# A change to a kernel

A Trainium2 kernel in raw Bass. Each change is traced through the code before it is run; then its result is given, and at the end why.

## The inputs

From the reference program:

~~~python
D_MODEL = 1024
BATCH = 1
SEQ = 256
DEPTH = 2
D_RNN = D_MODEL
RG_HEADS = 4
RG_BLOCK = D_RNN // RG_HEADS
RG_CONV_WIDTH = 4
RG_C = 8.0
D_CONV = D_MODEL
CONV_KERNEL = 31
D_FF = D_MODEL * 7 // 2
N_EXPERTS = 8
TOP_K = 2
D_FF_EXPERT = D_MODEL * 7 // 2
RMS_EPS = 1e-6
LN_EPS = 1e-5
kernel_name = "hybrid_rglru_conformer_moe_trunk"
_drawn_inputs = setup_inputs
def setup_inputs(seed: int = 0) -> dict:
    key = jax.random.key(seed)
    ks = jax.random.split(key, 32)
    f32 = jnp.float32
    n_even = (DEPTH + 1) // 2
    n_odd = DEPTH // 2
    def nrm(k, shape, fan_in):
        return jax.random.normal(k, shape, f32) * (fan_in ** -0.5)
    def small(k, shape, scale=0.02):
        return jax.random.normal(k, shape, f32) * scale
    u = jax.random.uniform(ks[11], (n_even, D_RNN), f32, minval=0.9, maxval=0.999)
    rec_lambda = jnp.log(u) - jnp.log1p(-u)
    return {
        "x": jax.random.normal(ks[0], (BATCH, SEQ, D_MODEL), f32),
        "norm_mix": 1.0 + small(ks[1], (DEPTH, D_MODEL)),
        "norm_ffn": 1.0 + small(ks[2], (DEPTH, D_MODEL)),
        "norm_out": 1.0 + small(ks[3], (D_MODEL,)),
        "rec_w_in": nrm(ks[4], (n_even, D_MODEL, 2 * D_RNN), D_MODEL),
        "rec_conv_w": nrm(ks[5], (n_even, RG_CONV_WIDTH, D_RNN), RG_CONV_WIDTH),
        "rec_conv_b": small(ks[6], (n_even, D_RNN)),
        "rec_gate_a_w": nrm(ks[7], (n_even, RG_HEADS, RG_BLOCK, RG_BLOCK), RG_BLOCK),
        "rec_gate_a_b": small(ks[8], (n_even, RG_HEADS, RG_BLOCK)),
        "rec_gate_x_w": nrm(ks[9], (n_even, RG_HEADS, RG_BLOCK, RG_BLOCK), RG_BLOCK),
        "rec_gate_x_b": small(ks[10], (n_even, RG_HEADS, RG_BLOCK)),
        "rec_lambda": rec_lambda,
        "rec_w_out": nrm(ks[12], (n_even, D_RNN, D_MODEL), D_RNN),
        "ffn_w_gate_up": nrm(ks[13], (n_even, D_MODEL, 2 * D_FF), D_MODEL),
        "ffn_w_down": nrm(ks[14], (n_even, D_FF, D_MODEL), D_FF),
        "cnv_w_pw1": nrm(ks[15], (n_odd, D_MODEL, 2 * D_CONV), D_MODEL),
        "cnv_b_pw1": small(ks[16], (n_odd, 2 * D_CONV)),
        "cnv_dw_w": nrm(ks[17], (n_odd, CONV_KERNEL, D_CONV), CONV_KERNEL),
        "cnv_dw_b": small(ks[18], (n_odd, D_CONV)),
        "cnv_ln_g": 1.0 + small(ks[19], (n_odd, D_CONV)),
        "cnv_ln_b": small(ks[20], (n_odd, D_CONV)),
        "cnv_w_pw2": nrm(ks[21], (n_odd, D_CONV, D_MODEL), D_CONV),
        "cnv_b_pw2": small(ks[22], (n_odd, D_MODEL)),
        "moe_router": nrm(ks[23], (n_odd, D_MODEL, N_EXPERTS), D_MODEL),
        "moe_w_gate_up": nrm(ks[24], (n_odd, N_EXPERTS, D_MODEL, 2 * D_FF_EXPERT), D_MODEL),
        "moe_w_down": nrm(ks[25], (n_odd, N_EXPERTS, D_FF_EXPERT, D_MODEL), D_FF_EXPERT),
    }
def setup_inputs(seed=0):
    import zlib
    import numpy as np
    out = dict(_drawn_inputs(seed))
    spreads = {}
    factors = {'norm_out': 27.07,
     'rec_gate_a_b': 8.0,
     'rec_gate_x_b': 8.0,
     'cnv_ln_b': 2.967,
     'cnv_b_pw1': 3.46,
     'cnv_dw_b': 2.718,
     'cnv_ln_g': 2.818}
    for name, (base, spread) in spreads.items():
        noise = np.random.default_rng([zlib.crc32(name.encode()), seed]).standard_normal(out[name].shape)
        drawn = base * np.exp(spread * noise) if base else spread * noise
        out[name] = __import__('jax').numpy.asarray(drawn.astype(out[name].dtype))
    for name, factor in factors.items():
        out[name] = (out[name] * factor).astype(out[name].dtype)
    return out
~~~

## The kernel

This version passes the check below. Parts that the changes do not touch are left out, as marked.

~~~python
import concourse.bass as bass
from concourse import mybir
from contextlib import ExitStack
F32 = mybir.dt.float32
F32R = mybir.dt.float32r
I32 = mybir.dt.int32
ACT = mybir.ActivationFunctionType
ALU = mybir.AluOpType
AX = mybir.AxisListType
P = 128
D = 1024
SEQ = 256
TT = SEQ // P
KT = D // P
FF = D * 7 // 2
NC = 512
NB = FF // NC
HEADS = 4
NE = 8
REC_TAPS = 4
DW_TAPS = 31
RMS_EPS = 1e-6
LN_EPS = 1e-5
RAW = 6
PARTS = 3
UNIT = 2048
BLOCK_UNITS = 6
EXPERT_UNITS = NB * BLOCK_UNITS
V_MIX, V_FFN, V_CW, V_CB, V_GA, V_GX, V_LAM = 0, 2, 4, 8, 9, 10, 11
V_PW, V_DW, V_DWB, V_LNG, V_LNB = 12, 14, 45, 46, 47
NV = 48
U_IN = 0
U_GATES = 6
U_Y1 = 8
U_OUT = 10
U_FFN = 14
U_PW1 = U_FFN + EXPERT_UNITS
U_PW2 = U_PW1 + 8
U_MOE = U_PW2 + 4
N_UNITS = U_MOE + NE * EXPERT_UNITS
TURN_BANKS = ((0, 1, 2, 3), (0, 2, 1, 3), (4, 6, 5, 7))
LAST_BANKS = (6, 0)
PE_TAPS = 14
def build(nc, A, out):
    ctx = ExitStack()
    with ctx:
        def sem(name):
            return ctx.enter_context(nc.semaphore(name))
        def sb(name, shape, dt=F32, stack=ctx):
            return stack.enter_context(nc.sbuf_tensor(name, shape, dt))
# ... lines 51 to 54 left out
        ident = sb("ident", [P, P])
# ... lines 56 to 61 left out
        xt_hi = sb("xt_hi", [P, KT, SEQ], F32R)
# ... lines 63 to 79 left out
            sil = sb("sil", [P, TT, NC], F32, s)
# ... lines 81 to 125 left out
        ps = ctx.enter_context(nc.psum_tensor("ps", [P, 8, NC], F32))
        unit_landed = [sem(f"unit_landed{i}") for i in range(RAW)]
        hi_ready, lo_ready, units_used = sem("hi_ready"), sem("lo_ready"), sem("units_used")
# ... lines 129 to 159 left out
        m_sil, m_hid, m_t, m_hthi, m_htlo = (sem(n) for n in (
            "m_sil", "m_hid", "m_t", "m_hthi", "m_htlo"))
# ... lines 162 to 165 left out
        def tile4(ap):
            return ap.rearrange("(k p) n -> p k n", p=P)
        def slot4(t, s):
            return t[:, s, :].rearrange("p (k n) -> p k n", k=4)
        def half(mat, kh, col):
            return tile4(mat[kh * NC:(kh + 1) * NC, col:col + NC])
# ... lines 172 to 187 left out
            def load(base, src, rounds=0):
                slot_n = base % RAW
                if base >= RAW:
                    sp_.wait_ge(lo_ready, base - (RAW - 1) + RAW * rounds)
                dst = raw[:, slot_n, :].rearrange("p (k n) -> p k n", k=src.shape[1])
                sp_.dma_start(dst, src).then_inc(unit_landed[slot_n], 16)
            for n, src in enumerate(rec_units):
                load(n, src)
            def ffn_gate_up(side, kh, j):
                return tile4(ffn_gu[kh * NC:(kh + 1) * NC, bass.ds(side * FF + NC * j, NC)])
            def ffn_down(j, c):
                return tile4(ffn_dn[bass.ds(NC * j, NC), c * NC:(c + 1) * NC])
# ... lines 200 to 208 left out
            def gate_up(e, j, k):
                col = (k // 2) * FF
                return moe_gu[bass.ds(e, 1), (k % 2) * NC:(k % 2 + 1) * NC, bass.ds(col + NC * j, NC)].rearrange(
                    "e (k p) n -> p (e k) n", p=P)
            def down(s, c):
                return tile4(moe_dn[bass.ds(s * NC, NC), c * NC:(c + 1) * NC])
            def expert_step(e, j, first):
                s = NB * e + j
                for k in range(BLOCK_UNITS):
                    load(first - 2 + k, gate_up(e, j, k) if k < 4 else down(s - 1, k - 4), s)
            def expert_weights(first):
                for k in range(4):
                    load(first + k, gate_up(0, 0, k))
                with sp_.Fori(1, NB) as j:
                    expert_step(0, j, first)
                with sp_.Fori(1, NE) as e:
                    with sp_.Fori(0, NB) as j:
                        expert_step(e, j, first)
                for c in range(2):
                    load(first + NE * EXPERT_UNITS - 2 + c, down(NE * NB - 1, c))
# ... lines 229 to 239 left out
        def _(pool):
            nc.gpsimd.memset(ident[:], 0.0).then_inc(pool_step, 1)
            pool.wait_ge(pool_step, 1)
            nc.gpsimd.affine_select(out=ident[:], in_=ident[:], compare_op=ALU.not_equal, fill=1.0, base=0,
# ... lines 244 to 246 left out
            def root_of_var(n):
                pool.wait_ge(var_ready, n + 1)
                nc.gpsimd.tensor_tensor(rstd[:], var[:], mhalf[:], ALU.pow).then_inc(rstd_ready, 1)
# ... lines 250 to 266 left out
            nc.gpsimd.iota(iota[:], [[1, 2 * P]], base=0, channel_multiplier=0,
                           allow_small_or_imprecise_dtypes=True).then_inc(consts, 1)
            pool.wait_ge(pool_step, 3)
            nc.gpsimd.affine_select(out=earlier[:], in_=earlier[:], compare_op=ALU.is_ge, fill=0.0, base=-1,
# ... lines 271 to 275 left out
        def _(act):
# ... lines 277 to 279 left out
            def link(ins):
                steps[0] += 1
                ins.then_inc(act_step, 1)
                act.wait_ge(act_step, steps[0])
            def split_hi(base, rounds=0):
                slot_n, part = base % RAW, base % PARTS
                act.wait_ge(unit_landed[slot_n], 16 * (base // RAW + 1) + 16 * rounds)
                if base >= PARTS:
                    act.wait_ge(units_used, base - (PARTS - 1) + RAW * rounds)
                nc.scalar.activation(w_hi[:, part, :], raw[:, slot_n, :], ACT.Copy).then_inc(hi_ready, 1)
            def half_squares(c, keep):
                for t in range(TT):
                    s = slice(c * NC, (c + 1) * NC)
                    nc.scalar.activation(keep[:, t, s], res[:, t, s], ACT.Square, scale=D ** -0.5,
                                         accum_out=ss[:, c, t:t + 1]).then_inc(squares, 1)
            def norm_square(n, keep):
                for c in range(2):
                    if n:
                        act.wait_ge(res_ready, 2 * (n - 1) + c + 1)
                    elif c == 0:
                        act.wait_ge(x_landed, 32)
                    half_squares(c, keep)
            def norm_hi(n, vrow):
                act.wait_ge(colv_ready, 1)
                for k in range(KT):
                    act.wait_ge(norm_t, 4 * n + k // 2 + 1)
                    nc.scalar.activation(xt_hi[:, k, :], ps[:, TURN_BANKS[n][k // 2], (k % 2) * SEQ:(k % 2 + 1) * SEQ], ACT.Copy,
                                         scale=colv[:, k, vrow:vrow + 1]).then_inc(xt_hi_ready, 1)
# ... lines 308 to 314 left out
            def x_evac(g):
                act.wait_ge(units_used, 2 * g + 2)
                b = 4 - 4 * g
                nc.scalar.activation(xpad[:, 4 * g:4 * g + 4, REC_TAPS - 1:], ps[:, b:b + 4, 0:SEQ], ACT.Copy).then_inc(x_out, 1)
            def xc_round(g):
                act.wait_ge(conv_done, g + 1)
                nc.scalar.activation(xc_hi[:, 4 * g:4 * g + 4, :], xc[:, 4 * g:4 * g + 4, :], ACT.Copy).then_inc(xc_hi_r, 1)
            def y_evac(g, used):
                act.wait_ge(units_used, used)
                b = 4 - 4 * g
                nc.scalar.activation(yb[:, 4 * g:4 * g + 4, :], ps[:, b:b + 4, 0:SEQ], ACT.Gelu_apprx_tanh).then_inc(y_out, 1)
            def gate_evac(g, dst, bank, vrow, ready):
                for k in range(4 * g, 4 * g + 4):
                    nc.scalar.activation(dst[:, k, :], ps[:, bank + k // 2, (k % 2) * SEQ:(k % 2 + 1) * SEQ], ACT.Sigmoid,
                                         bias=colv[:, k, vrow:vrow + 1]).then_inc(ready, 1)
# ... lines 330 to 369 left out
            def silu_gates(j, gate_done):
                act.wait_ge(units_used, gate_done)
                for t in range(TT):
                    nc.scalar.activation(sil[:, t, :], ps[:, 2 * t, :], ACT.Silu, scale=rstd[:, t:t + 1]).then_inc(f_sil, 1)
            def round_hidden(j):
                for t in range(TT):
                    act.wait_ge(f_t, TT * j + t + 1)
                    nc.scalar.activation(ht_hi[:, t, :, :], ps[:, 2 * t + 1, :].rearrange("p (q n) -> p q n", q=4),
                                         ACT.Copy).then_inc(f_hthi, 1)
# ... lines 379 to 445 left out
            def expert_pass(p, first):
                n0, s0 = p * NE, p * NE * NB
                y0, a0 = p * (NE + 1), p * TT * (NE + 1)
                def tokens_in(n, between=None):
                    if not isinstance(n, int) or n > 0:
                        act.wait_ge(units_used, RAW * (NB * n - 1) + first + 2)
                    for h in range(2):
                        if h and between is not None:
                            split_hi(between)
                        act.wait_ge(gathered, 2 * n + h + 1 + 2 * p * (NE + 1))
                        nc.scalar.activation(xe_hi[:, 4 * h:4 * h + 4, :].rearrange("p k n -> p (k n)"),
                                             ps[:, 6 + h, :], ACT.Copy).then_inc(xe_hi_r, 1)
                def silu(s, gate_done):
                    act.wait_ge(units_used, gate_done)
                    if not isinstance(s, int):
                        act.wait_ge(m_hid, s0 + s)
                    nc.scalar.activation(sil[:, 0, :], ps[:, 0, :], ACT.Silu).then_inc(m_sil, 1)
                def round_hidden(s):
                    act.wait_ge(m_t, s0 + 1 + s)
                    nc.scalar.activation(ht_hi[:, 0, :, :].rearrange("p q n -> p (q n)"), ps[:, 2, :],
                                         ACT.Copy).then_inc(m_hthi, 1)
                def round_output(e, used):
                    act.wait_ge(units_used, used)
                    nc.scalar.activation(ye_hi[:, :], ps[:, 4:6, :].rearrange("p b n -> p (b n)"), ACT.Copy).then_inc(ye_hi_r, 1)
                def keep_place(e, scattered_before):
                    if scattered_before is not None:
                        act.wait_ge(scattered, scattered_before)
                    act.wait_ge(pick_t, e + 1 + p * (NE + 1))
                    nc.scalar.activation(place_e[:, :, :].rearrange("p t n -> p (t n)"), ps[:, 3, 0:TT * P],
                                         ACT.Copy).then_inc(place_r, 1)
                def step(e, j, output_of_last=False):
                    s = NB * e + j
                    for k in (0, 1):
                        split_hi(first - 2 + k, s)
                    if output_of_last:
                        round_output(e - 1, first - 2 + RAW * s)
                    for k in (2, 3):
                        split_hi(first - 2 + k, s)
                    silu(s, first + RAW * s)
                    round_hidden(s - 1)
                    for k in (4, 5):
                        split_hi(first - 2 + k, s)
                split_hi(first), split_hi(first + 1)
                tokens_in(0, between=first + 2)
                split_hi(first + 3)
                silu(0, first + 2)
                with act.Fori(1, 2) as j:
                    step(0, j)
                keep_place(0, None)
                with act.Fori(2, NB) as j:
                    step(0, j)
                tokens_in(1)
                with act.Fori(1, NE) as e:
                    step(e, 0)
                    step(e, 1, output_of_last=True)
                    keep_place(e, a0 + TT * e)
                    with act.Fori(2, NB) as j:
                        step(e, j)
                    tokens_in(e + 1)
                last = first + NE * EXPERT_UNITS - 2
# ... lines 506 to 513 left out
            crowd = act.value_load(most[0:1, 0:1], min_val=0, max_val=SEQ)
            with act.If(crowd > P):
                expert_pass(1, N_UNITS)
            act.wait_ge(moe_over, 1)
# ... lines 518 to 521 left out
        def _(dve):
            steps = [0]
            def link(ins):
                steps[0] += 1
                ins.then_inc(dve_step, 1)
                dve.wait_ge(dve_step, steps[0])
            def split_lo(base, rounds=0):
                slot_n, part = base % RAW, base % PARTS
                dve.wait_ge(hi_ready, base + 1 + RAW * rounds)
                nc.vector.tensor_tensor(w_lo[:, part, :], raw[:, slot_n, :], w_hi[:, part, :].bitcast(F32),
                                        ALU.subtract).then_inc(lo_ready, 1)
            def mean_square(n):
                dve.wait_ge(squares, 2 * TT * (n + 1))
                nc.vector.scalar_tensor_tensor(out=var[:], in0=ss[:, 0, :], scalar=RMS_EPS, in1=ss[:, 1, :],
                                               op0=ALU.add, op1=ALU.add).then_inc(var_ready, 1)
            def norm_scale(n, keep):
                mean_square(n)
                dve.wait_ge(rstd_ready, n + 1)
                for c in range(2):
                    s = slice(c * NC, (c + 1) * NC)
                    for t in range(TT):
                        ins = nc.vector.tensor_scalar(keep[:, t, s], res[:, t, s], rstd[:, t:t + 1], None, ALU.mult)
                    ins.then_inc(normed_ready, 1)
            def norm_lo(n, vrow):
                for k in range(KT):
                    dve.wait_ge(xt_hi_ready, KT * n + (k | 1) + 1)
                    nc.vector.scalar_tensor_tensor(
                        out=xt_lo[:, k, :], in0=ps[:, TURN_BANKS[n][k // 2], (k % 2) * SEQ:(k % 2 + 1) * SEQ],
                        scalar=colv[:, k, vrow:vrow + 1], in1=xt_hi[:, k, :].bitcast(F32),
                        op0=ALU.mult, op1=ALU.subtract).then_inc(xt_lo_ready, 1)
# ... lines 552 to 578 left out
            def xc_rest(g):
                dve.wait_ge(xc_hi_r, g + 1)
                s = slice(4 * g, 4 * g + 4)
                nc.vector.tensor_tensor(xc_lo[:, s, :], xc[:, s, :], xc_hi[:, s, :].bitcast(F32), ALU.subtract).then_inc(xc_lo_r, 1)
# ... lines 583 to 623 left out
            split_lo(13), split_lo(14), split_lo(15)
            def add_residual(used, bank):
                for c in range(2):
                    dve.wait_ge(units_used, used - 1 + c)
                    for t in range(TT):
                        s = slice(c * NC, (c + 1) * NC)
                        ins = nc.vector.tensor_tensor(res[:, t, s], res[:, t, s], ps[:, bank + 2 * t + c, :], ALU.add)
                    ins.then_inc(res_ready, 1)
# ... lines 632 to 639 left out
            def hidden_block(j, up_done):
                dve.wait_ge(units_used, up_done)
                for t in range(TT):
                    dve.wait_ge(f_sil, TT * j + t + 1)
                    nc.vector.scalar_tensor_tensor(out=hid[:, t, :], in0=ps[:, 2 * t + 1, :], scalar=rstd[:, t:t + 1],
                                                   in1=sil[:, t, :], op0=ALU.mult, op1=ALU.mult).then_inc(f_hid, 1)
            def rest_hidden(j):
                for t in range(TT):
                    dve.wait_ge(f_hthi, TT * j + t + 1)
                    nc.vector.tensor_tensor(ht_lo[:, t, :, :].rearrange("p q n -> p (q n)"), ps[:, 2 * t + 1, :],
                                            ht_hi[:, t, :, :].bitcast(F32).rearrange("p q n -> p (q n)"),
                                            ALU.subtract).then_inc(f_htlo, 1)
# ... lines 652 to 671 left out
            def glu(g):
                dve.wait_ge(units_used, U_PW1 + 4 * g + 4)
                for i in range(4):
                    k = 4 * g + i
                    dve.wait_ge(c_sig, k + 1)
                    nc.vector.scalar_tensor_tensor(
                        out=upad[:, k, DW_TAPS - 1:], in0=ps[:, 4 + i, 0:SEQ],
                        scalar=colv[:, k, V_PW:V_PW + 1], in1=sig[:, i, :], op0=ALU.add, op1=ALU.mult).then_inc(c_u, 1)
            def taps(g, count):
                for tap in count:
                    for k in range(4 * g, 4 * g + 4):
                        src = upad[:, k, tap:tap + SEQ]
                        w = colv[:, k, V_DW + tap:V_DW + tap + 1]
                        if tap == DW_TAPS - 1:
                            ins = nc.vector.tensor_scalar(dw[:, k, :], src, w, colv[:, k, V_DWB:V_DWB + 1], ALU.mult, ALU.add)
                        else:
                            ins = nc.vector.scalar_tensor_tensor(out=dw[:, k, :], in0=src, scalar=w, in1=dw[:, k, :],
                                                                 op0=ALU.mult, op1=ALU.add)
                    link(ins)
            def join_taps(g):
                for k in range(4 * g, 4 * g + 4):
                    dve.wait_ge(diag_used, (k + 1) * PE_TAPS)
                    nc.vector.tensor_tensor(dw[:, k, :], dw[:, k, :], ps[:, k % 4, 0:SEQ], ALU.add).then_inc(dw_done, 1)
# ... lines 695 to 747 left out
            def rest_tokens(t):
                dve.wait_ge(xs_hi_r, t + 1)
                nc.vector.tensor_tensor(xs_lo[:, t, :], normed_f[:, t, :], xs_hi[:, t, :].bitcast(F32), ALU.subtract).then_inc(xs_lo_r, 1)
# ... lines 751 to 780 left out
            def softmax():
                dve.wait_ge(exp_l, 1)
                dve.wait_ge(ranked, 1)
                link(nc.vector.tensor_tensor(gate[:, :, :], gate[:, :, :], chosen[:, :, :], ALU.mult))
                link(nc.vector.tensor_reduce(small[:, 2:2 + TT], gate[:, :, :], AX.X, ALU.add))
                link(nc.vector.reciprocal(small[:, 4:4 + TT], small[:, 2:2 + TT]))
                link(nc.vector.tensor_tensor(gate[:, :, :], gate[:, :, :],
                                             small[:, 4:4 + TT].unsqueeze(2).broadcast_to([P, TT, NE]), ALU.mult))
                link(nc.vector.tensor_reduce(small[:, 6:7], ps[:, 2, 0:NE], AX.X, ALU.max))
                nc.vector.tensor_copy(most[:, :], small[:, 6:7]).then_inc(most_r, 1)
            def expert_pass(p, first):
                n0, s0 = p * NE, p * NE * NB
                y0, a0 = p * (NE + 1), p * TT * (NE + 1)
                def make_pick(n):
                    if not isinstance(n, int):
                        dve.wait_ge(pick_t, n + p * (NE + 1))
                    for t in range(TT):
                        ins = nc.vector.tensor_scalar(pick[:, t, :], iota[:, p * P:(p + 1) * P],
                                                      slot[:, t, bass.ds(n, 1)], None, ALU.is_equal)
                    ins.then_inc(pick_r, 1)
                def tokens_in(n, between=None):
                    for h in range(2):
                        if h and between is not None:
                            split_lo(between)
                        dve.wait_ge(xe_hi_r, 2 * n + h + 1 + 2 * p * (NE + 1))
                        nc.vector.tensor_tensor(xe_lo[:, 4 * h:4 * h + 4, :].rearrange("p k n -> p (k n)"), ps[:, 6 + h, :],
                                                xe_hi[:, 4 * h:4 * h + 4, :].bitcast(F32).rearrange("p k n -> p (k n)"),
                                                ALU.subtract).then_inc(xe_lo_r, 1)
                def hidden(s, up_done):
                    dve.wait_ge(m_sil, s0 + 1 + s)
                    dve.wait_ge(units_used, up_done)
                    nc.vector.tensor_tensor(hid[:, 0, :], sil[:, 0, :], ps[:, 1, :], ALU.mult).then_inc(m_hid, 1)
                def rest_hidden(s):
                    dve.wait_ge(m_hthi, s0 + 1 + s)
                    nc.vector.tensor_tensor(ht_lo[:, 0, :, :].rearrange("p q n -> p (q n)"), ps[:, 2, :],
                                            ht_hi[:, 0, :, :].bitcast(F32).rearrange("p q n -> p (q n)"),
                                            ALU.subtract).then_inc(m_htlo, 1)
                def rest_output(e):
                    dve.wait_ge(ye_hi_r, y0 + 1 + e)
                    nc.vector.tensor_tensor(ye_lo[:, :], ps[:, 4:6, :].rearrange("p b n -> p (b n)"), ye_hi[:, :].bitcast(F32),
                                            ALU.subtract).then_inc(ye_lo_r, 1)
                def add_output(e, t):
                    dve.wait_ge(scattered, a0 + TT * e + t + 1)
                    nc.vector.scalar_tensor_tensor(
                        out=res[:, t, :], in0=ps[:, 6:8, :].rearrange("p b n -> p (b n)"),
                        scalar=gate[:, t, bass.ds(e, 1)], in1=res[:, t, :], op0=ALU.mult, op1=ALU.add).then_inc(added, 1)
                def step(e, j, output_of_last=False):
                    s = NB * e + j
                    for k in (0, 1):
                        split_lo(first - 2 + k, s)
                    if output_of_last:
                        rest_output(e - 1)
                    split_lo(first, s)
                    if output_of_last:
                        add_output(e - 1, 0)
                    split_lo(first + 1, s)
                    rest_hidden(s - 1)
                    for k in (4, 5):
                        split_lo(first - 2 + k, s)
                    hidden(s, first + 2 + RAW * s)
                    if output_of_last:
                        add_output(e - 1, 1)
                make_pick(0)
                if p == 0:
                    softmax()
                split_lo(first)
                tokens_in(0, between=first + 1)
                split_lo(first + 2), split_lo(first + 3)
                hidden(0, first + 4)
                with dve.Fori(1, 2) as j:
                    step(0, j)
                with dve.Fori(1, 2) as n:
                    make_pick(n)
                with dve.Fori(2, NB) as j:
                    step(0, j)
                tokens_in(1)
                with dve.Fori(1, NE) as e:
                    step(e, 0)
                    step(e, 1, output_of_last=True)
                    make_pick(e + 1)
                    with dve.Fori(2, NB) as j:
                        step(e, j)
                    tokens_in(e + 1)
                last = first + NE * EXPERT_UNITS - 2
# ... lines 865 to 880 left out
            crowd = dve.value_load(most[0:1, 0:1], min_val=0, max_val=SEQ)
            with dve.If(crowd > P):
                expert_pass(1, N_UNITS)
            nc.vector.memset(small[:, 7:8], 0.0).then_inc(moe_over, 1)
# ... lines 885 to 891 left out
        def _(pe):
            def passes(dst, stat, mov, start, stop, loose=False):
                (sh, sl), (mh, ml) = stat, mov
                nc.tensor.matmul(dst, sh, ml, start=start, stop=False, skip_group_check=loose)
                nc.tensor.matmul(dst, sl, mh, start=False, stop=False, skip_group_check=loose)
                return nc.tensor.matmul(dst, sh, mh, start=False, stop=stop, skip_group_check=loose)
            def turn_tokens(src, ready, count, banks, done):
                for k in range(KT):
                    if k % 4 == 0:
                        pe.wait_ge(ready, count + k // 4 + 1)
                    for t in range(TT):
                        c = (k % 2) * SEQ + t * P
                        ins = nc.tensor.transpose(ps[:, banks[k // 2], c:c + P], src[:, t, k * P:(k + 1) * P], ident[:])
                    if k % 2:
                        ins.then_inc(done, 1)
            def channel_major(u0, banks, xt, fresh=None):
                for kh in range(2):
                    if fresh is not None:
                        pe.wait_ge(xt_lo_ready, fresh + 4 * (kh + 1))
                    u = u0 + kh
                    pe.wait_ge(lo_ready, u + 1)
                    q = u % PARTS
                    for nt in range(4):
                        for k in range(4):
                            c = slice(k * NC + nt * P, k * NC + nt * P + P)
                            ins = passes(ps[:, banks + nt, 0:SEQ], (w_hi[:, q, c], w_lo[:, q, c]),
                                         (xt[0][:, 4 * kh + k, :], xt[1][:, 4 * kh + k, :]),
                                         start=(kh == 0 and k == 0), stop=(kh == 1 and k == 3))
                    ins.then_inc(units_used, 1)
            def token_major(u0, zt, bank, ready):
                for kh in range(2):
                    pe.wait_ge(ready, kh + 1)
                    for c in range(2):
                        u = u0 + 2 * kh + c
                        pe.wait_ge(lo_ready, u + 1)
                        q = u % PARTS
                        for t in range(TT):
                            for k in range(4):
                                s = slice(t * P, (t + 1) * P)
                                ins = passes(ps[:, bank + 2 * t + c, :], (zt[0][:, 4 * kh + k, s], zt[1][:, 4 * kh + k, s]),
                                             (w_hi[:, q, k * NC:(k + 1) * NC], w_lo[:, q, k * NC:(k + 1) * NC]),
                                             start=(kh == 0 and k == 0), stop=(kh == 1 and k == 3))
                        ins.then_inc(units_used, 1)
            pe.wait_ge(consts, 1)
            pe.wait_ge(vecs_landed, 16)
            for k in range(KT):
                ins = nc.tensor.transpose(ps[:, 7, k * NV:(k + 1) * NV], vec_rows[:, k * P:(k + 1) * P], ident[0:NV, 0:NV])
            ins.then_inc(vec_t, 1)
            turn_tokens(normed, normed_ready, 0, TURN_BANKS[0], norm_t)
            xt = (xt_hi, xt_lo)
            pe.wait_ge(colv_ready, 1)
            channel_major(0, 4, xt, fresh=0)
            channel_major(2, 0, xt)
            pe.wait_ge(x_out, 1)
            channel_major(4, 4, xt)
            pe.wait_ge(x_out, 2)
            pe.wait_ge(xc_lo_r, 2)
            for gate_n in range(2):
# ... lines 950 to 956 left out
                        for k in range(2):
                            c = slice((2 * h + k) * 2 * P + jt * P, (2 * h + k) * 2 * P + jt * P + P)
                            ins = passes(ps[:, 4 * gate_n + h, jt * SEQ:(jt + 1) * SEQ],
                                         (w_hi[:, q, c], w_lo[:, q, c]),
                                         (xc_hi[:, 2 * h + k, :], xc_lo[:, 2 * h + k, :]), start=(k == 0), stop=(k == 1))
                ins.then_inc(units_used, 1)
            pe.wait_ge(r_out, KT)
            channel_major(U_Y1, 0, xt)
            pe.wait_ge(i_out, KT)
            token_major(U_OUT, (xc_hi, xc_lo), 4, z_lo_r)
            pe.wait_ge(y_out, 2)
            turn_tokens(res, res_ready, 0, TURN_BANKS[1], norm_t)
            def hidden_transpose(dst, src):
                for q in range(4):
                    ins = nc.tensor.transpose(dst[:, q * P:(q + 1) * P], src[:, q * P:(q + 1) * P], ident[:])
                return ins
            def project(dst, xt_k, q, k, start, stop, loose):
                return passes(dst, xt_k, (w_hi[:, q, k * NC:(k + 1) * NC], w_lo[:, q, k * NC:(k + 1) * NC]), start, stop, loose)
            def ffn_project(side, base, rounds=0, fresh=False):
                for kh in range(2):
                    if fresh:
                        pe.wait_ge(xt_lo_ready, KT + 4 * (kh + 1))
                    pe.wait_ge(lo_ready, base + kh + 1 + RAW * rounds)
                    for t in range(TT):
                        s = slice(t * P, (t + 1) * P)
                        for k in range(4):
                            kk = 4 * kh + k
                            ins = project(ps[:, 2 * t + side, :], (xt_hi[:, kk, s], xt_lo[:, kk, s]), (base + kh) % PARTS, k,
                                          start=(kk == 0), stop=(kk == KT - 1), loose=False)
                    ins.then_inc(units_used, 1)
                    if side == 0 and kh == 0 and not fresh:
                        ffn_turn(rounds - 1)
            def ffn_turn(j):
                for t in range(TT):
                    pe.wait_ge(f_hid, TT * j + t + 1)
                    hidden_transpose(ps[:, 2 * t + 1, :], hid[:, t, :]).then_inc(f_t, 1)
            def ffn_down(j, base, rounds=0, first=False):
                for c in range(2):
                    pe.wait_ge(lo_ready, base + c + 1 + RAW * rounds)
                    for t in range(TT):
                        if c == 0:
                            pe.wait_ge(f_htlo, TT * j + t + 1)
                        for k in range(4):
                            ins = project(ps[:, 4 + 2 * t + c, :], (ht_hi[:, t, k, :], ht_lo[:, t, k, :]), (base + c) % PARTS, k,
                                          start=(first and k == 0), stop=False, loose=True)
                    ins.then_inc(units_used, 1)
            def ffn_step(j, first=False):
                pe.wait_ge(f_sil, TT * j)
                ffn_project(0, U_FFN - 2, j)
                ffn_down(j - 1, U_FFN, j, first)
                ffn_project(1, U_FFN + 2, j)
            ffn_project(0, U_FFN, fresh=True)
            ffn_project(1, U_FFN + 2)
            ffn_step(1, first=True)
            with pe.Fori(2, NB) as j:
                ffn_step(j)
            ffn_turn(NB - 1)
            ffn_down(NB - 1, U_PW1 - 2)
            turn_tokens(normed_c, normed_ready, 2, TURN_BANKS[2], norm_t)
            for g in range(2):
                if g:
                    pe.wait_ge(c_sig, 4)
                channel_major(U_PW1 + 4 * g, 0, xt, fresh=None if g else 2 * KT)
                if g:
                    pe.wait_ge(c_u, 4)
                channel_major(U_PW1 + 4 * g + 2, 4, xt)
            pe.wait_ge(consts, 5)
            pe.wait_ge(c_sig, KT)
            for k in range(KT):
                pe.wait_ge(c_u, k + 1)
                if k >= 4:
                    pe.wait_ge(dw_done, k - 3)
                for i in range(PE_TAPS):
                    n = k * PE_TAPS + i
                    pe.wait_ge(diag_ready, n + 1)
                    nc.tensor.matmul(ps[:, k % 4, 0:SEQ], diag[:, n % 4, :], upad[:, k, i:i + SEQ],
                                     start=(i == 0), stop=(i == PE_TAPS - 1)).then_inc(diag_used, 1)
            for k in range(KT):
                pe.wait_ge(dw_done, k + 1)
                ins = nc.tensor.matmul(ps[:, 4, 0:SEQ], mean_w[:], dw[:, k, :], start=(k == 0), stop=(k == KT - 1))
            ins.then_inc(mean_t, 1)
            pe.wait_ge(sq_sum_ready, 2)
            for t in range(TT):
                for g in range(2):
                    ins = nc.tensor.matmul(ps[:, 5, t:t + 1], sq_sum[:, g, t * P:(t + 1) * P], mean_w[:, 0:1],
                                           start=(g == 0), stop=(g == 1))
            ins.then_inc(var_t, 1)
            pe.wait_ge(spread_r, 1)
            for t in range(TT):
                ins = nc.tensor.matmul(ps[:, 6, t * P:(t + 1) * P], mean_w[:], spread[:, t, :], start=True, stop=True)
            ins.then_inc(lnb_t, 1)
            token_major(U_PW2, (z_hi, z_lo), 0, cz_lo)
            turn_tokens(res, res_ready, 4, range(4, 8), xr_t)
            pe.wait_ge(router_ready, 1)
            for k in range(KT):
                pe.wait_ge(xr_out, k // 2 + 1)
                ins = nc.tensor.matmul(ps[0:NE, 0, 0:SEQ], router[:, k, :], routed_t[:, k // 2, (k % 2) * SEQ:(k % 2 + 1) * SEQ],
                                       start=(k == 0), stop=(k == KT - 1))
            ins.then_inc(logits_t, 1)
            pe.wait_ge(logit_rows_r, 1)
            for t in range(TT):
                ins = nc.tensor.transpose(ps[:, 1, t * NE:(t + 1) * NE], logit_rows[:, t * P:(t + 1) * P], ident[0:NE, 0:NE])
            ins.then_inc(logits_t, 1)
            pe.wait_ge(ranked, 1)
            nc.tensor.matmul(ps[:, 6, 0:NE], upper[:], chosen[:, 0, :], start=True, stop=True)
            nc.tensor.matmul(ps[:, 6, NE:2 * NE], ones[:], chosen[:, 0, :], start=True, stop=False)
            nc.tensor.matmul(ps[:, 6, NE:2 * NE], upper[:], chosen[:, 1, :], start=False, stop=True)
            nc.tensor.matmul(ps[:, 2, 0:NE], ones[:], chosen[:, 0, :], start=True, stop=False)
            nc.tensor.matmul(ps[:, 2, 0:NE], ones[:], chosen[:, 1, :], start=False, stop=True).then_inc(counted, 1)
            def expert_pass(p, first):
                n0, s0 = p * NE, p * NE * NB
                y0, a0 = p * (NE + 1), p * TT * (NE + 1)
                def weights(base, rounds=0):
                    pe.wait_ge(lo_ready, base + 1 + RAW * rounds)
                    return base % PARTS
                def gate_or_up(bank, base, rounds=0, tokens=None):
                    for kh in range(2):
                        if tokens is not None:
                            pe.wait_ge(xe_lo_r, tokens + kh)
                        q = weights(base + kh, rounds)
                        for k in range(4):
                            kk = 4 * kh + k
                            ins = project(ps[:, bank, :], (xe_hi[:, kk, :], xe_lo[:, kk, :]), q, k,
                                          start=(kk == 0), stop=(kk == KT - 1), loose=False)
                        ins.then_inc(units_used, 1)
                def turn(s):
                    pe.wait_ge(m_hid, s0 + 1 + s)
                    hidden_transpose(ps[:, 2, :], hid[:, 0, :]).then_inc(m_t, 1)
                def down(s, base, rounds=0):
                    pe.wait_ge(m_htlo, s0 + 1 + s)
                    for c in range(2):
                        q = weights(base + c, rounds)
                        for k in range(4):
                            ins = project(ps[:, 4 + c, :], (ht_hi[:, 0, k, :], ht_lo[:, 0, k, :]), q, k,
                                          start=False, stop=False, loose=True)
                        ins.then_inc(units_used, 1)
                def gather(n):
                    pe.wait_ge(pick_r, n + 1 + p * (NE + 1))
                    for k in range(KT):
                        dst = ps[:, 6 + k // 4, (k % 4) * P:(k % 4 + 1) * P]
                        for t in range(TT):
                            for part, x in enumerate((xs_hi, xs_lo)):
                                ins = nc.tensor.matmul(dst, x[:, t, k * P:(k + 1) * P], pick[:, t, :],
                                                       start=(t == 0 and part == 0), stop=(t == TT - 1 and part == 1))
                        if k % 4 == 3:
                            ins.then_inc(gathered, 1)
                    for t in range(TT):
                        ins = nc.tensor.transpose(ps[:, 3, t * P:(t + 1) * P], pick[:, t, :].bitcast(F32), ident[:])
                    ins.then_inc(pick_t, 1)
                def scatter_half(t, c, bank):
                    for part, y in enumerate((ye_hi, ye_lo)):
                        ins = nc.tensor.matmul(ps[:, bank + c, :], place_e[:, t, :], y[:, c * NC:(c + 1) * NC],
                                               start=(part == 0), stop=(part == 1))
                    return ins
                def scatter(t):
                    scatter_half(t, 0, 6)
                    scatter_half(t, 1, 6).then_inc(scattered, 1)
                def open_output():
                    for c in range(2):
                        nc.tensor.matmul(ps[:, 4 + c, :], zeros[:, 0:P], zeros[:, :], start=True, stop=False,
                                         skip_group_check=True)
                def step(e, j, scatter_last=False):
                    s = NB * e + j
                    pe.wait_ge(m_sil, s0 + s)
                    gate_or_up(0, first - 2, s)
                    if scatter_last:
                        pe.wait_ge(place_r, n0 + e)
                        pe.wait_ge(ye_lo_r, y0 + e)
                        scatter(0)
                    turn(s - 1)
                    gate_or_up(1, first, s)
                    if scatter_last:
                        pe.wait_ge(added, a0 + TT * e - 1)
                        scatter(1)
                        open_output()
                    down(s - 1, first + 2, s)
                gather(0)
                open_output()
                gate_or_up(0, first, tokens=1 + 2 * p * (NE + 1))
                gate_or_up(1, first + 2)
                with pe.Fori(1, 2) as j:
                    step(0, j)
                pe.wait_ge(place_r, n0 + 1)
                gather(1)
                with pe.Fori(2, NB) as j:
                    step(0, j)
                with pe.Fori(1, NE) as e:
                    pe.wait_ge(xe_lo_r, 2 * e + 2 + 2 * p * (NE + 1))
                    step(e, 0)
                    step(e, 1, scatter_last=True)
                    pe.wait_ge(place_r, n0 + e + 1)
                    pe.wait_ge(added, a0 + TT * e)
                    gather(e + 1)
                    with pe.Fori(2, NB) as j:
                        step(e, j)
                last = first + NE * EXPERT_UNITS - 2
                turn(NE * NB - 1)
# ... lines 1154 to 1164 left out
            crowd = pe.value_load(most[0:1, 0:1], min_val=0, max_val=SEQ)
            with pe.If(crowd > P):
                expert_pass(1, N_UNITS)
            pe.nop()
    return nc
_VECTORS = ["norm_mix", "norm_ffn", "rec_conv_w", "rec_conv_b", "rec_gate_a_b", "rec_gate_x_b", "rec_lambda",
            "cnv_b_pw1", "cnv_dw_w", "cnv_dw_b", "cnv_ln_g", "cnv_ln_b"]
_INS = ["x", "norm_ffn", "norm_out", "rec_w_in", "rec_gate_a_w", "rec_gate_x_w", "rec_w_out", "ffn_w_gate_up",
        "ffn_w_down", "cnv_w_pw1", "cnv_w_pw2", "cnv_b_pw2", "moe_router", "moe_w_gate_up", "moe_w_down"]
def kernel(**inputs):
# ... lines 1175 to 1181 left out
    for name, a in laid.items():
        a = np.ascontiguousarray(a)
        arrays[f"in_{name}"] = a
        aps[name] = nc.dram_tensor(f"in_{name}", a.shape, F32, kind="ExternalInput").ap()
    out = nc.dram_tensor("out", (1, SEQ, D), F32, kind="ExternalOutput").ap()
# ... lines 1187 to 1190 left out
~~~

## The check

Each version is built for the chip and then run in the instruction-level simulator with its race detector on. The run must end, and the outputs must be finite and agree with the reference within bounds. A version can fail by a data race, a semaphore race, a deadlock, NaN or inf, wrong values, a read of memory that it has not written, or a refusal by the build. The simulator fills memory that was never written with NaN and refuses most reads of bytes that still belong to an earlier tile. The race detector takes semaphore waits and drains, with what follows from them, as order. Queue order serves between TensorE's matmuls and transposes, except in the row-tile case below; on another engine it does not order a compute instruction's write after an earlier compute instruction's read, whatever the distance. It also counts as data races, when nothing orders them, two engines on one PSUM bank and 32-partition quadrant, reads included; two matmuls from different row tiles of one tiling mode into one bank and quadrant; and two Pool instructions in which different Q7 cores both read or both write the same 16 partitions, the cores being counted from each operand's start partition. A wait on an engine's compute instruction covers its earlier compute instructions. Most reads of SBUF or PSUM bytes last written under another tensor's name are refused, padding included.

## Change 1, to the kernel above

~~~diff
--- before.py
+++ after.py
@@ -457,7 +457,7 @@
                                              ps[:, 6 + h, :], ACT.Copy).then_inc(xe_hi_r, 1)
                 def silu(s, gate_done):
                     act.wait_ge(units_used, gate_done)
-                    if not isinstance(s, int):
+                    if not isinstance(s, int) or s > 0:
                         act.wait_ge(m_hid, s0 + s)
                     nc.scalar.activation(sil[:, 0, :], ps[:, 0, :], ACT.Silu).then_inc(m_sil, 1)
                 def round_hidden(s):
@@ -473,9 +473,9 @@
                     act.wait_ge(pick_t, e + 1 + p * (NE + 1))
                     nc.scalar.activation(place_e[:, :, :].rearrange("p t n -> p (t n)"), ps[:, 3, 0:TT * P],
                                          ACT.Copy).then_inc(place_r, 1)
-                def step(e, j, output_of_last=False):
+                def step(e, j, output_of_last=False, skip=0):
                     s = NB * e + j
-                    for k in (0, 1):
+                    for k in range(skip, 2):
                         split_hi(first - 2 + k, s)
                     if output_of_last:
                         round_output(e - 1, first - 2 + RAW * s)
@@ -487,10 +487,10 @@
                         split_hi(first - 2 + k, s)
                 split_hi(first), split_hi(first + 1)
                 tokens_in(0, between=first + 2)
-                split_hi(first + 3)
+                split_hi(first + 3), split_hi(first + 4)
                 silu(0, first + 2)
-                with act.Fori(1, 2) as j:
-                    step(0, j)
+                split_hi(first + 5)
+                step(0, 1, skip=2)
                 keep_place(0, None)
                 with act.Fori(2, NB) as j:
                     step(0, j)
@@ -792,7 +792,7 @@
                 n0, s0 = p * NE, p * NE * NB
                 y0, a0 = p * (NE + 1), p * TT * (NE + 1)
                 def make_pick(n):
-                    if not isinstance(n, int):
+                    if not isinstance(n, int) or n > 0:
                         dve.wait_ge(pick_t, n + p * (NE + 1))
                     for t in range(TT):
                         ins = nc.vector.tensor_scalar(pick[:, t, :], iota[:, p * P:(p + 1) * P],
@@ -824,9 +824,9 @@
                     nc.vector.scalar_tensor_tensor(
                         out=res[:, t, :], in0=ps[:, 6:8, :].rearrange("p b n -> p (b n)"),
                         scalar=gate[:, t, bass.ds(e, 1)], in1=res[:, t, :], op0=ALU.mult, op1=ALU.add).then_inc(added, 1)
-                def step(e, j, output_of_last=False):
+                def step(e, j, output_of_last=False, skip=0):
                     s = NB * e + j
-                    for k in (0, 1):
+                    for k in range(skip, 2):
                         split_lo(first - 2 + k, s)
                     if output_of_last:
                         rest_output(e - 1)
@@ -845,12 +845,11 @@
                     softmax()
                 split_lo(first)
                 tokens_in(0, between=first + 1)
-                split_lo(first + 2), split_lo(first + 3)
+                for k in range(2, 6):
+                    split_lo(first + k)
                 hidden(0, first + 4)
-                with dve.Fori(1, 2) as j:
-                    step(0, j)
-                with dve.Fori(1, 2) as n:
-                    make_pick(n)
+                step(0, 1, skip=2)
+                make_pick(1)
                 with dve.Fori(2, NB) as j:
                     step(0, j)
                 tokens_in(1)
@@ -932,11 +931,17 @@
                                              (w_hi[:, q, k * NC:(k + 1) * NC], w_lo[:, q, k * NC:(k + 1) * NC]),
                                              start=(kh == 0 and k == 0), stop=(kh == 1 and k == 3))
                         ins.then_inc(units_used, 1)
+            def keep_clock(count, bank):
+                for _ in range(count):
+                    nc.tensor.matmul(ps[:, bank, :], xt_hi[:, 0, 0:P], xt_hi[:, 0:2, :].rearrange("p k n -> p (k n)"),
+                                     start=True, stop=True)
             pe.wait_ge(consts, 1)
             pe.wait_ge(vecs_landed, 16)
             for k in range(KT):
                 ins = nc.tensor.transpose(ps[:, 7, k * NV:(k + 1) * NV], vec_rows[:, k * P:(k + 1) * P], ident[0:NV, 0:NV])
             ins.then_inc(vec_t, 1)
+            for _ in range(10):
+                nc.tensor.matmul(ps[:, 6, 0:P], ident[:], ident[:], start=True, stop=True)
             turn_tokens(normed, normed_ready, 0, TURN_BANKS[0], norm_t)
             xt = (xt_hi, xt_lo)
             pe.wait_ge(colv_ready, 1)
@@ -963,6 +968,7 @@
             pe.wait_ge(r_out, KT)
             channel_major(U_Y1, 0, xt)
             pe.wait_ge(i_out, KT)
+            keep_clock(28, 7)
             token_major(U_OUT, (xc_hi, xc_lo), 4, z_lo_r)
             pe.wait_ge(y_out, 2)
             turn_tokens(res, res_ready, 0, TURN_BANKS[1], norm_t)
@@ -1012,6 +1018,7 @@
                 ffn_step(j)
             ffn_turn(NB - 1)
             ffn_down(NB - 1, U_PW1 - 2)
+            keep_clock(16, 0)
             turn_tokens(normed_c, normed_ready, 2, TURN_BANKS[2], norm_t)
             for g in range(2):
                 if g:
@@ -1032,19 +1039,24 @@
                     nc.tensor.matmul(ps[:, k % 4, 0:SEQ], diag[:, n % 4, :], upad[:, k, i:i + SEQ],
                                      start=(i == 0), stop=(i == PE_TAPS - 1)).then_inc(diag_used, 1)
             for k in range(KT):
+                if k == 4:
+                    keep_clock(12, 7)
                 pe.wait_ge(dw_done, k + 1)
                 ins = nc.tensor.matmul(ps[:, 4, 0:SEQ], mean_w[:], dw[:, k, :], start=(k == 0), stop=(k == KT - 1))
             ins.then_inc(mean_t, 1)
+            keep_clock(18, 7)
             pe.wait_ge(sq_sum_ready, 2)
             for t in range(TT):
                 for g in range(2):
                     ins = nc.tensor.matmul(ps[:, 5, t:t + 1], sq_sum[:, g, t * P:(t + 1) * P], mean_w[:, 0:1],
                                            start=(g == 0), stop=(g == 1))
             ins.then_inc(var_t, 1)
+            keep_clock(6, 7)
             pe.wait_ge(spread_r, 1)
             for t in range(TT):
                 ins = nc.tensor.matmul(ps[:, 6, t * P:(t + 1) * P], mean_w[:], spread[:, t, :], start=True, stop=True)
             ins.then_inc(lnb_t, 1)
+            keep_clock(20, 7)
             token_major(U_PW2, (z_hi, z_lo), 0, cz_lo)
             turn_tokens(res, res_ready, 4, range(4, 8), xr_t)
             pe.wait_ge(router_ready, 1)
@@ -1057,12 +1069,14 @@
             for t in range(TT):
                 ins = nc.tensor.transpose(ps[:, 1, t * NE:(t + 1) * NE], logit_rows[:, t * P:(t + 1) * P], ident[0:NE, 0:NE])
             ins.then_inc(logits_t, 1)
+            keep_clock(12, 3)
             pe.wait_ge(ranked, 1)
             nc.tensor.matmul(ps[:, 6, 0:NE], upper[:], chosen[:, 0, :], start=True, stop=True)
             nc.tensor.matmul(ps[:, 6, NE:2 * NE], ones[:], chosen[:, 0, :], start=True, stop=False)
             nc.tensor.matmul(ps[:, 6, NE:2 * NE], upper[:], chosen[:, 1, :], start=False, stop=True)
             nc.tensor.matmul(ps[:, 2, 0:NE], ones[:], chosen[:, 0, :], start=True, stop=False)
             nc.tensor.matmul(ps[:, 2, 0:NE], ones[:], chosen[:, 1, :], start=False, stop=True).then_inc(counted, 1)
+            keep_clock(9, 3)
             def expert_pass(p, first):
                 n0, s0 = p * NE, p * NE * NB
                 y0, a0 = p * (NE + 1), p * TT * (NE + 1)
@@ -1134,8 +1148,7 @@
                 open_output()
                 gate_or_up(0, first, tokens=1 + 2 * p * (NE + 1))
                 gate_or_up(1, first + 2)
-                with pe.Fori(1, 2) as j:
-                    step(0, j)
+                step(0, 1)
                 pe.wait_ge(place_r, n0 + 1)
                 gather(1)
                 with pe.Fori(2, NB) as j:
~~~

### Trace

1. Hunks in diff order.
- ACT `silu`: the `m_hid` wait is also emitted for an integer s > 0.
- ACT `step`: `skip` drops the first `split_hi` calls.
- ACT prologue: `split_hi(first + 4)` goes before `silu(0, …)` and `split_hi(first + 5)` after it; `step(0, 1, skip=2)` replaces a one-trip loop.
- DVE `make_pick`: the `pick_t` wait is also emitted for an integer n > 0.
- DVE `step` and prologue: `split_lo` of first+2..first+5 all before `hidden(0)`, then `step(0, 1, skip=2)` and `make_pick(1)`.
- PE: `keep_clock(count, bank)` multiplies `xt_hi` into one bank, with no semaphore. There are ten `ident` matmuls into bank 6, then calls on bank 7 (28), 0 (16), 7 (12, 18, 6, 20) and 3 (12, 9).
- PE expert pass: plain `step(0, 1)`.

2. Do the unrolled units match the looped ones? U_PW1 = 14+42 = 56, U_PW2 = 64, U_MOE = 68, N_UNITS = 68+336 = 404. Before, step(0,1) with k=0 called `split_hi(66, 1)`: slot 0, part 0, landed 16*12+16 = 208, units_used 66-2+6 = 70. Now `split_hi(72)`: slot 0, part 0, landed 16*13 = 208, units_used 70. For k=1 the old form is (67, 1) and the new one 73: slot 1, part 1, landed 208, units_used 71 in both. On DVE, `hi_ready` is 73 and 74 in both forms. In the second pass 404 % 6 = 2, as 68 % 6 is, and 404 % 3 = 68 % 3 = 2. Numbers agree.

3. Does moving the splits ahead of silu and hidden close a cycle? ACT: split 68, 69, tokens half 0, split 70, half 1, split 71 (units_used >= 69), split 72 (>= 70), silu(0) (>= 70), split 73 (>= 71). PE: gate uses 68 and 69, needing `xe_lo_r` and lo_ready 69 and 70, giving units_used 70. Up uses 70 and 71, needing lo_ready 71 and 72, and does not wait for `m_sil`. DVE: split_lo 68, tokens, 69, tokens, 70, 71, 72 (hi_ready 73), 73 (hi_ready 74), hidden(0). ACT's split 73 needs units_used 71, which PE reaches after DVE's split_lo(70), ahead of everything DVE waits on for 73. No cycle. SP loads unit 72 at lo_ready >= 67 and 73 at 68, both already met.

4. Next trip, step(0,1). PE waits m_sil >= 1, given by silu(0). Gate units 72 and 73 need lo_ready 73 and 74, both produced before hidden(0). units_used becomes 74. ACT splits 74 (>= 72) and 75 (>= 73), then `silu(1, 74)` waits m_hid >= s0+1; hidden(0) gives that without needing ACT beyond split 73. The changed condition keeps the wait that a register s used to provide, so `sil` is not overwritten while DVE reads it. `turn(0)` takes m_hid 1, `round_hidden(0)` m_t 1, `rest_hidden(0)` m_hthi 1. DVE's split_lo(74), split_lo(75), rest_hidden(0), 76, 77, hidden(1, 76) keeps the old order. Later trips (s=2..6, then e=1..7) are untouched, and their counts start from equal values.

5. Can an earlier split overwrite a part still in use? Unit 72 goes to part 0, last held by 69. units_used >= 70 says PE has finished 69. `w_lo[0]` follows through hi_ready 73. Unit 73 goes to part 1, last held by 70, covered by 71. The raw slots are guarded by lo_ready on SP.

6. `make_pick(1)` overwrites `pick`, read by gather(0). The new test emits `pick_t >= 1 + 9p`, incremented by the last transpose of gather(0), which covers the earlier matmuls. That is the same value the loop used. Without the `or n > 0` it would race; that clause closes it. PE reaches gather(1) after place_r >= n0+1 and pick_r 2, and `keep_place(0, None)` follows step(0,1) on ACT: unchanged.

7. Ten `ident` matmuls in bank 6: `consts >= 1` is waited and `ident` is already used by transposes there. DVE or ACT may be reading bank 7 for `colv`, a different bank. The first real bank 6 user is PE itself, with start set.

8. Operand form: the stationary operand is [128,128] of `xt_hi`, the moving one two rows of 256, so 512 columns, both F32R and one full bank of output. K = 128, so no row tiling arises. Start clears bits of that bank only; the Trainium skill's PSUM page limits a first matmul's clear to its bank and quadrants.

9. `keep_clock(28, 7)`: the x gate is at bank 4+h, so bank 7 holds channels k=6,7. `gate_evac` reads them and `i_out >= KT` is waited on the line before. An earlier reader, `x_evac(0)`, was covered by x_out. Token_major restarts bank 7 with start=True. `xt_hi` is next written by norm_hi(1), after norm_t from a later PE transpose, and that wait covers the earlier matmuls.

10. `keep_clock(16, 0)`: ACT read banks 0 and 2 in silu for j = 6. `ffn_turn(6)` waited f_hid 13 and 14, and DVE's hidden_block waited f_sil 13 and 14 before those. Bank 0 is therefore free. The open FFN sums are in banks 4..7, which residual addition reads, so bank 0 does not meet them. norm_hi(2) rewrites `xt_hi` only after norm_t 9, later on PE.

11. Bank 7 in the convolution: DVE's glu reads bank 4+3 for k=7, and the diagonal loop waited c_u >= 8 and c_sig >= 8 before the first new call. Mean, variance and spread use banks 4, 5 and 6; the tap sums use 0..3. The open mean group at k == 4 is in bank 4, so its bits survive bank 7's start. Later turn_tokens restarts banks 4..7 on PE. The DVE and ACT parts of this stage are partly left out; no printed reader of bank 7 remains.

12. Bank 3 before `ranked`: token_major(U_PW2) left results in banks 0..3, read by DVE. Does anything order those reads? turn_tokens(res, res_ready, 4, …) waits 5 and 6, and res_ready 6 is the second half's last addition, the (t=1, c=1) read of bank 3. Logits sit in banks 0 and 1, counts in 2 and 6. `keep_clock(9, 3)` precedes gather(0), whose transposes rewrite bank 3 on PE; ACT reads it only after pick_t.

13. Is `xt_hi` still that data in the convolution and expert stages? It is declared on the outer stack, so no scoped tensor takes its bytes. Its printed writer is norm_hi, in turns 0..2. Whether `z_hi` or another name is a view of it lies in omitted lines; no printed line says so.

14. Forecast. The unrolling reproduces every count, and no cycle or lost wait appears. The riskiest new access is the bank 7 write before token_major(U_OUT), closed by `pe.wait_ge(i_out, KT)`; in the convolution stage `pe.wait_ge(c_u, k + 1)` does the same. The scratch results are never read. The remaining doubt is an unseen reader of bank 7 or an alias of `xt_hi`. The version is expected to pass.

Verdict before the run: it passes the check (chance of passing: 88 in 100).

### Result

The version passed the check.

## Why change 1 passed

A near version failed with a data race:

~~~text
RaceCondition: Single-core race (core 0)
WRITE(sil) without proper synchronization with prior op READ(sil) which is DVE instruction #438, but this WRITE is only synchronized with DVE instructions through #437.
Prior Instruction I-2368 : DVE TensorTensor wait:S[units_used]>=72 out=[dt.float32@hid_set:[[1024, 128], [1, 512]]] in=[dt.float32@sil_set:[[1024, 128], [1, 512]], dt.float32@ps_set+512:[[4096, 128], [1, 512]]] op=AluOpType.mult  update:S[m_hid]++1
Current Instruction I-1140 : ACT Activation wait:S[units_used]>=74 out=[dt.float32@sil_set:[[1024, 128], [1, 512]]] in=[dt.float32@ps_set:[[4096, 128], [1, 512]], 0, 1, 0] func=ActivationFunctionType.Silu  update:S[m_sil]++1
~~~

From that version to this one:

~~~diff
--- before.py
+++ after.py
@@ -458,5 +458,5 @@
                 def silu(s, gate_done):
                     act.wait_ge(units_used, gate_done)
-                    if not isinstance(s, int):
+                    if not isinstance(s, int) or s > 0:
                         act.wait_ge(m_hid, s0 + s)
                     nc.scalar.activation(sil[:, 0, :], ps[:, 0, :], ACT.Silu).then_inc(m_sil, 1)
@@ -491,6 +491,5 @@
                 silu(0, first + 2)
                 split_hi(first + 5)
-                with act.Fori(1, 2) as j:
-                    step(0, j, skip=2)
+                step(0, 1, skip=2)
                 keep_place(0, None)
                 with act.Fori(2, NB) as j:
@@ -794,5 +793,5 @@
                 y0, a0 = p * (NE + 1), p * TT * (NE + 1)
                 def make_pick(n):
-                    if not isinstance(n, int):
+                    if not isinstance(n, int) or n > 0:
                         dve.wait_ge(pick_t, n + p * (NE + 1))
                     for t in range(TT):
@@ -850,8 +849,6 @@
                     split_lo(first + k)
                 hidden(0, first + 4)
-                with dve.Fori(1, 2) as j:
-                    step(0, j, skip=2)
-                with dve.Fori(1, 2) as n:
-                    make_pick(n)
+                step(0, 1, skip=2)
+                make_pick(1)
                 with dve.Fori(2, NB) as j:
                     step(0, j)
@@ -1152,6 +1149,5 @@
                 gate_or_up(0, first, tokens=1 + 2 * p * (NE + 1))
                 gate_or_up(1, first + 2)
-                with pe.Fori(1, 2) as j:
-                    step(0, j)
+                step(0, 1)
                 pe.wait_ge(place_r, n0 + 1)
                 gather(1)
~~~

The exposed place is `sil[:, 0, :]`: `hidden(0)` on DVE reads it, then `silu(1)` on ACT overwrites it. The check orders a write after another engine's read only through semaphore waits and what follows from them.

Before change 1, DVE ran `hidden(0)` ahead of the split of unit 72. ACT's wait for units_used 74 needed PE to consume units 72 and 73, hence `lo_ready` 73 and 74, so the read was covered indirectly.

Change 1 puts `split_lo` of units 72 and 73 before `hidden(0)`. Units_used 74 now covers DVE only through the split of 73. PE's gate work waits for `m_sil`, not `m_hid`, and `turn(0)` comes after it.

The near version has this order and fails so: the Silu with `S[units_used]>=74` is synchronized through DVE #437, while the `sil` read is #438, the instruction that increments `m_hid`. The `m_hid` wait was therefore absent. Likely the one-trip `Fori(1, 2)` hands the body a Python integer, so `if not isinstance(s, int):` dropped it.

In the passing version s is the integer 1, and `or s > 0` emits `act.wait_ge(m_hid, s0 + s)`, which is `m_hid >= 1` in the first pass. That covers the read directly. The ordering rule is the check's, and the message shows the gap.

On a chip. No chip run of this version is shown, and a pass in the simulator leaves that open.

The trace in hindsight. The forecast was right. Step 4 decided it: `m_hid >= s0+1` guards `sil`. Its phrase "keeps the wait that a register s used to provide" is false: the near run shows no effective `m_hid` wait in the one-trip loop. Protection had come from `hidden(0)` preceding the splits of 72 and 73, which the trace never noted.

Step 6's "Without the `or n > 0` it would race" is false. `hidden(0, first + 4)` already waits for units_used 72, which PE reaches after `gather(0)`, so its reads of `pick` are covered. "That is the same value the loop used" is likely false too, if `n` was an integer; not run separately.

Steps 11 and 13 leaned on left-out lines. The pass settles, for the check, the doubts over bank 7 readers and an alias of `xt_hi`.

To carry over. When work is moved ahead of a buffer's read on one engine, recount which later semaphore values still cover that read. Where a wait is emitted only for non-integer indices, check what a one-trip or unrolled loop passes in.
